# A change to a kernel

A Trainium2 kernel in Tile. Each change is traced through the code before it is run; then its result is given, and at the end why.

## The inputs

From the reference program:

~~~python
D_MODEL = 1024
BATCH = 1
SEQ = 512
DEPTH = 1
DEC_BATCH = 1
DEC_SEQ = 32
PAST_LEN = 256
CHUNK = 64
PLE_DIM = 256
EPS = 1e-6
NEG_INF = -1e30
N_HEADS_A = 16
HEAD_DIM_A = 64
ATT_WIDTH = N_HEADS_A * HEAD_DIM_A
LEFT_CHUNKS = 8
ATT_PAST = LEFT_CHUNKS * CHUNK
BAND = ATT_PAST + CHUNK
REL_CLIP = 128
SSM_EXPAND = 2
D_INNER = SSM_EXPAND * D_MODEL
SSM_HEAD_DIM = 64
N_HEADS_S = D_INNER // SSM_HEAD_DIM
N_GROUPS = 4
HEADS_PER_GROUP = N_HEADS_S // N_GROUPS
D_STATE = 128
SSM_CONV = 4
CONV_DIM = D_INNER + 2 * N_GROUPS * D_STATE
D_FF = 3 * D_MODEL
FFN_CONV = 3
IN_SIZES = (ATT_WIDTH, ATT_WIDTH, ATT_WIDTH, D_INNER, CONV_DIM, N_HEADS_S, 2 * D_MODEL)
N_IN = 3 * ATT_WIDTH + D_INNER + CONV_DIM + N_HEADS_S + 2 * D_MODEL
kernel_name = 'hybrid_streaming_band_attn_ssd_convffn_step'
~~~

The reference program's inputs, by name, type and shape:

~~~text
x_prompt: float32 [1, 512, 1024]
x_sample: float32 [1, 32, 1024]
cache_k: float32 [1, 1, 256, 16, 64]
cache_v: float32 [1, 1, 256, 16, 64]
state_ssm: float32 [1, 1, 32, 64, 128]
state_conv_ssm: float32 [1, 1, 3, 3072]
state_conv_ffn: float32 [1, 1, 2, 6144]
p_prompt: float32 [1, 1, 512, 256]
p_sample: float32 [1, 1, 32, 256]
g_mix: float32 [1, 1024]
w_in: float32 [1, 1024, 10272]
b_gate: float32 [1, 2048]
g_q: float32 [1, 64]
g_k: float32 [1, 64]
rel_bias: float32 [1, 16, 257]
conv_ssm_w: float32 [1, 4, 3072]
conv_ssm_b: float32 [1, 3072]
dt_bias: float32 [1, 32]
a_log: float32 [1, 32]
d_skip: float32 [1, 32]
g_ssm: float32 [1, 2048]
w_proj_a: float32 [1, 1024, 1024]
w_proj_b: float32 [1, 2048, 1024]
w_out: float32 [1, 1024, 1024]
g_ffn: float32 [1, 1024]
w_up: float32 [1, 1024, 6144]
ffn_conv_w: float32 [1, 3, 6144]
ffn_conv_b: float32 [1, 6144]
w_down: float32 [1, 3072, 1024]
g_ple: float32 [1, 1024]
w_ple_gate: float32 [1, 1024, 1024]
w_ple: float32 [1, 256, 1024]
~~~

## The kernel

This version passes the check below. Parts that the changes do not touch are left out, as marked.

~~~python
from collections import deque
from contextlib import ExitStack
import concourse.bass as bass
import concourse.tile as tile
from concourse import mybir
from concourse._compat import with_exitstack
from concourse.masks import make_identity
F32 = mybir.dt.float32
F32R = mybir.dt.float32r
AF = mybir.ActivationFunctionType
ALU = mybir.AluOpType
MUL, ADD, SUB, MAX, MIN = ALU.mult, ALU.add, ALU.subtract, ALU.max, ALU.min
D = 1024
SEQ = 512
SMP = 32
T = SEQ + SMP
HALF = T // 2
KD = 8
PAST = 256
NKS = PAST + SMP
NPAIR = 8
NG = 4
DFF = 3072
CONV = 3072
PLE = 256
EPS = 1e-6
NEG = -1e30
EROW = 640
XW = 3 + SEQ + 3 + SMP
UW = 2 + SEQ + 2 + SMP
C_Z, C_XS, C_B, C_C, C_DT, C_G = 3072, 5120, 7168, 7680, 8192, 8224
def dense_steps():
    def proj(g):
        return [("xbc", "B", g), ("xbc", "C", g)] + [("xbc", "x", i) for i in range(4 * g, 4 * g + 4)]
    def z(g):
        return [("z", i) for i in range(4 * g, 4 * g + 4)]
    def qkv(m):
        return [("qk", m, 0), ("qk", m, 1), ("v", m)]
# ... lines 39 to 48 left out
    def up(t):
        return [(n, i) for i in range(8 * t, 8 * t + 8) for n in ("ug", "uv")]
    def down(t):
        return [("down", t, m) for m in range(8)]
# ... lines 53 to 86 left out
def unit_order():
    return [u for st in dense_steps() for u in units_of(st)]
V_GMIX, V_GSSM, V_GFFN, V_GPLE = 0, 8, 24, 32
V_BG = 40
V_GQ, V_GK = 56, 57
V_DSK = 58
V_CW, V_CB = 74, 74 + 96
V_FW, V_FB = 194, 194 + 144
V_N = 386
@with_exitstack
def trunk(ctx: ExitStack, tc: tile.TileContext, a):
    nc = tc.nc
    V, S, G = nc.vector, nc.scalar, nc.gpsimd
    last_pe = [None]
    class Ordered:
        def _pin(self, ins):
            if last_pe[0] is not None:
                tc.add_manual_dep(ins.ins, last_pe[0].ins.name, ORDER, reason="order")
            last_pe[0] = ins
            return ins
        def matmul(self, *args, **kw):
            return self._pin(nc.tensor.matmul(*args, **kw))
        def transpose(self, *args, **kw):
            return self._pin(nc.tensor.transpose(*args, **kw))
    PE = Ordered()
    order = unit_order()
    LE = "natural_log_exp_and_others"
    ORDER = mybir.DependencyInfo(mybir.DependencyClass.NoSync, mybir.DependencyReason.DATA)
    const = ctx.enter_context(tc.tile_pool(name="const", bufs=1))
    wp = ctx.enter_context(tc.tile_pool(name="wp", bufs=1))
    ep = ctx.enter_context(tc.tile_pool(name="ep", bufs=1))
    pp = ctx.enter_context(tc.tile_pool(name="pp", bufs=1, space=bass.MemoryType.PSUM))
    dram = ctx.enter_context(tc.tile_pool(name="dram", bufs=1, space=bass.MemoryType.DRAM))
    tp = ctx.enter_context(tc.tile_pool(name="tp", bufs=1))
    sp_stack = ExitStack()
    pools = {"sp": sp_stack.enter_context(tc.tile_pool(name="sp", bufs=1))}
# ... lines 123 to 126 left out
    def slot(dt=F32, name="t", src=None):
        src = free_slots if src is None else src
        pool, i = src.popleft()
        t = pool.tile([128, T], dt, tag=f"t{i}", name=name, bufs=1)
        held[id(t)] = (t, pool, i, src)
        return t
    def done(*ts):
        for t in ts:
            _, pool, i, src = held.pop(id(t))
            src.append((pool, i))
    def eslot(name="e", dt=F32):
        return ep.tile([128, XW], dt, tag="e", name=name, bufs=6)
    def dps(name="dps"):
        return pp.tile([128, 2, 512], F32, tag="d", name=name, bufs=2)
    def sps(name="sps"):
        return pp.tile([128, 512], F32, tag="s", name=name, bufs=4)
    def spt(shape, tag, bufs):
        return pools["sp"].tile(shape, F32, tag=tag, name=tag, bufs=bufs)
    def h2(ap):
        return ap.rearrange("p (h f) -> p h f", f=HALF)
    def pv(ps, p0=0, p1=128):
        return ps[p0:p1, :, :HALF]
    def big(name):
        return const.tile([128, T], F32, tag=name, name=name)
    S.preload_act_table_set(LE)
    vec = const.tile([128, V_N], F32, name="vec")
    xt = []
    def load_x(k):
        t = slot(name="xin", src=qkv_slots)
        nc.sync.dma_start(t, a["xT"][:, k, :])
        xt.append(t)
    nc.sync.dma_start(vec[:, 0:V_BG], a["vec"][:, 0:V_BG])
    load_x(0)
    r0 = wp.tile([128, 2, 1024], F32, tag="wr", name="wr", bufs=2)
    for k, c0, c1 in ((1, 0, 256), (2, 256, 512), (4, 512, 1024)):
        for u in range(2):
            nc.sync.dma_start(r0[:, u, c0:c1], a["w"][0, :, u, c0:c1])
        while len(xt) <= k:
            load_x(len(xt))
    for k in range(5, KD):
        load_x(k)
    r1 = wp.tile([128, 2, 1024], F32, tag="wr", name="wr", bufs=2)
# ... lines 169 to 173 left out
    ctx_s = const.tile([128, 24, 3], F32, name="ctx_s")
    nc.sync.dma_start(ctx_s, a["ctx_s"])
    hb = const.tile([128, 2, 32], F32, name="hb")
    ctx_f = const.tile([128, 48, 2], F32, name="ctx_f")
    cso = const.tile([128, 24, 6], F32, name="cso")
    cfo = const.tile([128, 48, 4], F32, name="cfo")
# ... lines 180 to 189 left out
    PF = 1
    def load(j):
        if 2 * j < len(order) and j not in raws:
            r = wp.tile([128, 2, 1024], F32, tag="wr", name="wr", bufs=2)
            nc.sync.dma_start(r, a["w"][j])
            raws[j] = r
    def prep(u):
        if u >= len(order) or u in ready or u in used:
            return
        load(u // 2)
        r = raws[u // 2][:, u % 2, :]
        hi = wp.tile([128, 1024], F32R, tag="wh", name="wh", bufs=2)
        lo = wp.tile([128, 1024], F32R, tag="wl", name="wl", bufs=2)
# ... lines 203 to 209 left out
    def prep_part(u, r, c0, c1):
        hi, lo = ready[u]
        return (S.copy(hi[:, c0:c1], r[:, c0:c1]),
                V.tensor_tensor(lo[:, c0:c1], r[:, c0:c1], hi[:, c0:c1].bitcast(F32), op=SUB))
    class Joined:
        def __init__(self, *t):
            self.t = t
        def __getitem__(self, k):
            c0, c1 = k[1].start, k[1].stop
            return self.t[c0 // 512][k[0], c0 % 512 : c0 % 512 + c1 - c0]
    class Banks:
        def __init__(self, *t):
            self.t = t
        def __getitem__(self, k):
            return self.t[k[1]][k[0], k[2]]
    third = []
    def prep_third():
        third.extend(slot(F32R, n) for n in ("wh", "wh", "wl", "wl"))
        ready[2] = Joined(*third[:2]), Joined(*third[2:])
        return [prep_part(2, r1[:, 0, :], c, c + 512) for c in (0, 512)][-1]
    pos = [0]
    def next_unit(kind, k0, c0):
        u = pos[0]
        assert order[u] == (kind, k0, c0), (order[u], kind, k0, c0)
        pos[0] += 1
        for i in range(u, u + PF + 1):
            prep(i)
        used.add(u)
        return ready.pop(u)
    def mm3(ps, wh, wl, ah, al, first, last):
        for n, (w, x) in enumerate(((wh, ah), (wh, al), (wl, ah))):
            for h in range(2):
                PE.matmul(
                    ps[:, h, :HALF],
                    lhsT=w,
                    rhs=x[:, h * HALF : (h + 1) * HALF],
                    start=first and n == 0,
                    stop=last and n == 2,
                )
# ... lines 249 to 251 left out
    class Dense:
        def __init__(self):
            self.steps = dense_steps()
            self.i = 0
            self.count = 0
            self.cur = None
            self.later = []
# ... lines 259 to 271 left out
        def chunk(self):
# ... lines 273 to 286 left out
            else:
                wh, wl = c
            mm3(ps, wh, wl, *acts[n], n == 0, n == len(ch) - 1)
            self.count += 1
            if n + 1 < len(ch):
                self.cur = (ps, ch, acts, n + 1)
                return
# ... lines 294 to 296 left out
        def start(self):
            sts = self.steps[:3]
            pss = [dps() for _ in range(2)]
            ws = [next_unit(*units_of(st)[0]) for st in sts[:2]]
            pss.append(Banks(sps("dpa"), sps("dpb")))
            pos[0] += 1
            used.add(2)
            ws.append(ready.pop(2))
            seq = [(n, i) for n in range(KD) for i in range(2)] + [(n, 2) for n in range(KD)]
            for j, (n, i) in enumerate(seq):
                w = ws[i]
                o = 128 * n
                mm3(pss[i], w[0][:, o : o + 128], w[1][:, o : o + 128], *acts_of[sts[i][0]](sts[i])[n], n == 0,
# ... lines 310 to 315 left out
            for f in [xbc_evac(ps, *st[1:]) for st, ps in zip(sts, pss)]:
                f()
            self.defer(4, dt_product)
        def run(self, n):
            for _ in range(n):
                self.chunk()
        def until(self, st):
            e = self.steps.index(st)
            while self.i <= e:
                self.chunk()
        def defer(self, n, fn):
            self.later.append((self.count + n, fn))
    dense = Dense()
    def split(x):
        hi, lo = slot(F32R, "hi"), slot(F32R, "lo")
        S.copy(hi, x)
        V.tensor_tensor(lo, x, hi.bitcast(F32), op=SUB)
        return hi, lo
    last = []
    def split_g(x, g):
        hi, lo = slot(F32R, "hi"), slot(F32R, "lo")
        last[:] = (S.activation(hi, x, AF.Copy, scale=g),
                   V.scalar_tensor_tensor(lo, x, g, hi.bitcast(F32), op0=MUL, op1=SUB))
        return hi, lo
    def add_sq(acc, x, first, eng):
        if first:
            S.activation(acc, x, AF.Square)
        else:
            q = eslot("sq")
            S.activation(q[:, :T], x, AF.Square)
            eng.tensor_tensor(acc, acc, q[:, :T], op=ADD)
    def sum_parts(acc):
        hi, lo = eslot("ah", F32R), eslot("al", F32R)
        S.copy(hi[:, :T], acc)
        V.tensor_tensor(lo[:, :T], acc, hi[:, :T].bitcast(F32), op=SUB)
        return hi, lo
    def rstd_of(dst, acc, scale, after=None):
        pre = S.preload_act_table_set(LE) if after else None
        if after:
            tc.add_manual_dep(pre.ins, after[-1].ins.name, ORDER, reason="table")
        for h in range(2):
            sl = slice(h * HALF, (h + 1) * HALF)
            ps = sps("rps")
            if after:
                for n, part in enumerate(acc):
                    PE.matmul(ps[:, :HALF], lhsT=ones_r, rhs=part[:, sl], start=n == 0, stop=n == 1)
            else:
                PE.matmul(ps[:, :HALF], lhsT=ones, rhs=acc[:, sl], start=True, stop=True)
            ln = S.activation(dst[:, sl], ps[:, :HALF], AF.Ln, bias=eps, scale=scale)
            if pre is not None:
                tc.add_manual_dep(ln.ins, pre.ins.name, ORDER, reason="table")
            S.activation(dst[:, sl], dst[:, sl], AF.Exp, scale=-0.5)
    hx = []
    acc = big("acc")
    rw = [prep(u) for u in range(2)]
    for k in range(KD):
        hx.append(split_g(xt[k], vec[:, V_GMIX + k : V_GMIX + k + 1]))
        if k in (0, 1, 3):
            for u in range(2):
                part = prep_part(u, rw[u], (0, 256, 0, 512)[k], (256, 512, 0, 1024)[k])
        if k == 0:
            sq0 = S.activation(acc, xt[0], AF.Square)
            tc.add_manual_dep(sq0.ins, part[0].ins.name, ORDER, reason="order")
    last_w = prep_third()
    tc.add_manual_dep(last_w[0].ins, last[0].ins.name, ORDER, reason="order")
    nc.sync.dma_start(hb, a["hb"].unsqueeze(0).to_broadcast([128, 2, 32]))
    nc.sync.dma_start(ctx_f, a["ctx_f"])
    ones = const.tile([128, 128], F32, name="ones")
    G.memset(ones, 1.0)
    ident = const.tile([128, 128], F32, name="ident")
    make_identity(nc, ident)
    ones_r = const.tile([128, 128], F32R, name="ones_r")
    G.tensor_copy(ones_r, ones)
    bones = const.tile([128, 128], F32R, name="bones")
    G.memset(bones.bitcast(F32), 0.0)
    for j in range(0, 128, 64):
        G.tensor_copy(bones[j : j + 64, j : j + 64], ones[j : j + 64, j : j + 64])
    tri = const.tile([128, 128], F32, name="tri")
    G.affine_select(out=tri, in_=ones, pattern=[[1, 128]], compare_op=ALU.is_ge, fill=0.0,
                    base=0, channel_multiplier=-1)
    eps = const.tile([128, 1], F32, name="eps")
    G.memset(eps, EPS)
    for k in range(1, KD):
        q = eslot("sq")[:, :T]
        sq = S.activation(q, xt[k], AF.Square)
        add = V.tensor_tensor(acc, acc, q, op=ADD)
        tc.add_manual_dep(sq.ins, last_w[0].ins.name, ORDER, reason="order")
        tc.add_manual_dep(add.ins, last_w[1].ins.name, ORDER, reason="order")
    rstd = big("rstd")
    G.tensor_tensor(dtw.rearrange("p (k h) -> p k h", h=32), dtw.rearrange("p (k h) -> p k h", h=32),
                    vec[:, V_GMIX : V_GMIX + KD].unsqueeze(2).to_broadcast([128, KD, 32]), op=MUL)
    sel = const.tile([128, 32], F32, name="sel")
    for j in range(0, 128, 32):
        G.tensor_copy(sel[j : j + 32], ident[j : j + 32, j : j + 32])
    hv = const.tile([128, 138], F32, name="hv")
    hv0 = V.tensor_scalar(hv[:, 0:120], vec[:, V_CW : V_CW + 120], 0.5, None, op0=MUL)
    tc.add_manual_dep(hv0.ins, add.ins.name, ORDER, reason="order")
    V.tensor_scalar(hv[:, 120:136], vec[:, V_BG : V_BG + 16], 0.5, None, op0=MUL)
    V.tensor_scalar(hv[:, 136:137], vec[:, V_GQ : V_GQ + 1], -0.125, None, op0=MUL)
    gssm_h = const.tile([128, 16], F32, name="gssm_h")
    V.tensor_scalar(gssm_h, vec[:, V_GSSM : V_GSSM + 16], 0.5, None, op0=MUL)
    CH = 5
    tm = const.tile([128, 3, CH, 32], F32, name="tm")
    el = const.tile([128, CH, 32], F32, name="el")
    asc = dram.tile([CH, 32, 128], F32, name="asc")
    evec = dram.tile([16, EROW], F32, name="evec")
    bsc = [dram.tile([128, EROW], F32, name=f"bsc{h}", tag=f"bsc{h}") for h in range(16)]
    def dt_product():
        ps = [sps("dtp") for _ in range(2)]
        for h in range(2):
            for k in range(KD):
                j = 32 * (k % 4)
                PE.matmul(ps[h][j : j + 32, :HALF], lhsT=dtw[:, 32 * k : 32 * k + 32],
                          rhs=xt[k][:, h * HALF : (h + 1) * HALF], start=k < 4, stop=k >= 4)
        done(dtw_t, *xt)
        dtx = slot(name="dtx")
        for h in range(2):
            sl = slice(h * HALF, (h + 1) * HALF)
            V.tensor_tensor(dtx[:, sl], ps[h][:, :HALF], rstd[:, sl], op=MUL)
        dense.defer(6, lambda: dt_softplus(dtx))
    def dt_softplus(dtx):
        tps = sps("tps")
        for c in range(CH):
            q0, q1 = 128 * c, min(128 * c + 128, T)
            PE.matmul(tps[: q1 - q0, 32 * c : 32 * c + 32], lhsT=dtx[:, q0:q1], rhs=sel, start=True, stop=True)
        ws = [slot(name="dtt") for _ in range(2)]
        x, e, r, s2, p, ag = (w[:, 160 * i : 160 * i + 160].rearrange("p (c h) -> p c h", h=32)
                              for w in ws for i in range(3))
        G.memset(x[:, 4], 0.0)
        bb = hb[:, 0].unsqueeze(1)
        V.tensor_tensor(x[:, 0:4], tps[:, 0:128].rearrange("p (c h) -> p c h", h=32),
                        bb.to_broadcast([128, 4, 32]), op=ADD)
        V.tensor_tensor(x[:SMP, 4], tps[:SMP, 128:160], hb[:SMP, 0], op=ADD)
        S.activation(e, x, AF.Abs)
        S.activation(e, e, AF.Exp, scale=-1.0)
        V.tensor_scalar(r, e, 2.0, None, op0=ADD)
        V.reciprocal(r, r)
        V.tensor_tensor(e, e, r, op=MUL)
        V.tensor_tensor(s2, e, e, op=MUL)
        V.tensor_scalar(p, s2, 1.0 / 17, None, op0=MUL)
        for c in (15, 13, 11, 9, 7, 5, 3):
            V.scalar_tensor_tensor(p, p, 1.0 / c, s2, op0=ADD, op1=MUL)
        V.scalar_tensor_tensor(p, p, 1.0, e, op0=ADD, op1=MUL)
        V.tensor_scalar(x, x, 0.0, None, op0=MAX)
        dt = tm[:, 0]
        last_dt = V.scalar_tensor_tensor(dt, p, 2.0, x, op0=MUL, op1=ADD)
        ea = const.tile([128, 32], F32, name="ea")
        S.activation(ea, hb[:, 1], AF.Exp)
        V.scalar_tensor_tensor(ag, dt, -1.0, ea.unsqueeze(1).to_broadcast([128, CH, 32]), op0=MUL, op1=MUL)
        agf = ag.rearrange("p c h -> p (c h)")
        dense.defer(26, lambda: dt_sums(dtx, ws, r, dt, agf, last_dt))
    def dt_sums(dtx, ws, r, dt, agf, last_dt):
        cp = sps("cum")
        PE.matmul(cp[:, 0:128], lhsT=tri, rhs=agf[:, 0:128], start=True, stop=True)
        PE.matmul(cp[:SMP, 128:160], lhsT=tri[:SMP, :SMP], rhs=agf[:SMP, 128:160], start=True, stop=True)
        PE.matmul(cp[:, 160:288], lhsT=ones, rhs=agf[:, 0:128], start=True, stop=True)
        PE.matmul(cp[:, 288:320], lhsT=ones[:SMP], rhs=agf[:SMP, 128:160], start=True, stop=True)
        acs = tm[:, 1].rearrange("p c h -> p (c h)")
        V.tensor_copy(acs[:, 0:128], cp[:, 0:128])
        V.tensor_copy(acs[:SMP, 128:160], cp[:SMP, 128:160])
        S.activation(el.rearrange("p c h -> p (c h)"), cp[:, 160:320], AF.Exp)
        df = r.rearrange("p c h -> p (c h)")
        V.tensor_tensor(df[:, 0:128], cp[:, 160:288], acs[:, 0:128], op=SUB)
        V.tensor_tensor(df[:SMP, 128:160], cp[:SMP, 288:320], acs[:SMP, 128:160], op=SUB)
        dw = tm[:, 2].rearrange("p c h -> p (c h)")
        dtf = dt.rearrange("p c h -> p (c h)")
        for n, c0, c1 in ((128, 0, 128), (SMP, 128, 160)):
            S.activation(df[:n, c0:c1], df[:n, c0:c1], AF.Exp)
            V.tensor_tensor(dw[:n, c0:c1], df[:n, c0:c1], dtf[:n, c0:c1], op=MUL)
        fp = sps("acsf")
        for c in range(CH):
            n = min(128, T - 128 * c)
            o = 128 * c if c < 4 else 0
            t = fp if c < 4 else sps("acss")
            PE.matmul(t[:32, o : o + n], lhsT=agf[:n, 32 * c : 32 * c + 32], rhs=tri[:n, :n], start=True, stop=True)
        S.copy(dtx[0:32, 0:SEQ], fp[:32, 0:SEQ])
        S.copy(dtx[0:32, SEQ:T], t[:32, 0:SMP])
        nc.sync.dma_start(asc[0:4].rearrange("c h q -> h c q"),
                          dtx[0:32, 0:SEQ].rearrange("h (c q) -> h c q", q=128))
        nc.sync.dma_start(asc[4, :, 0:SMP], dtx[0:32, SEQ:T])
        done(dtx, *ws)
        dense.defer(4, lambda: bias_vector(last_dt))
    def bias_vector(last_dt):
        er, e0 = slot(name="er"), slot(name="e0")
        nc.sync.dma_start(er[0:16, 0:257], a["rb"])
        neg = V.tensor_scalar(er[0:16, 0:257], er[0:16, 0:257], -1.0, None, op0=MUL)
        tc.add_manual_dep(neg.ins, last_dt.ins.name, ORDER, reason="order")
        V.tensor_copy(e0[0:16, 0:383], er[0:16, 0:1].to_broadcast([16, 383]))
        nc.sync.dma_start(evec[:, 0:383], e0[0:16, 0:383])
        nc.sync.dma_start(evec[:, 383:EROW], er[0:16, 0:257])
        done(er, e0)
        for h in range(16):
            dense.defer(16 + 16 * h, lambda h=h: bias_rows(h))
    def bias_rows(h):
        nc.sync.dma_start(bsc[h], evec[h].unsqueeze(0).to_broadcast([128, EROW]))
    def toeplitz(h, n_part, off, n):
        b = bsc[h][0, off : off + n]
        return bass.AP(tensor=b.tensor, offset=b.offset, ap=[[EROW - 1, n_part], [1, n]])
    def evac_ext(ps, ext, n):
        V.tensor_tensor(ext[:, n : n + HALF], ps[:, 0, :HALF], rstd[:, 0:HALF], op=MUL)
        r = SEQ - HALF
        V.tensor_tensor(ext[:, n + HALF : n + SEQ], ps[:, 1, :r], rstd[:, HALF:SEQ], op=MUL)
        V.tensor_tensor(ext[:, 2 * n + SEQ : 2 * n + T], ps[:, 1, r:HALF], rstd[:, SEQ:T], op=MUL)
    xs = [None] * 16
    bc = {}
    tanhs = []
    def ep_xbc(ps, kind, i):
        xbc_evac(ps, kind, i)()
    def xbc_evac(ps, kind, i):
        if kind == "x":
            ti, dst = i, slot(name="xs")
            xs[i] = dst
        else:
            ti = (16 if kind == "B" else 20) + i
            dst = spt([128, T], "bc", 4)
            bc[kind, i] = dst
        ext = eslot("ext")
        G.memset(ext[:, 0:3], 0.0)
        G.tensor_copy(ext[:, 3 + SEQ : 6 + SEQ], ctx_s[:, ti, :])
        evac_ext(ps, ext, 3)
        G.tensor_copy(cso[:, ti, 0:3], ext[:, SEQ : SEQ + 3])
        G.tensor_copy(cso[:, ti, 3:6], ext[:, XW - 3 : XW])
        return lambda: xbc_conv(ext, ti, dst)
    def xbc_conv(ext, ti, dst):
        n = XW - 3
        y = eslot("cv")
        S.activation(y[:, :n], ext[:, 0:n], AF.Identity, scale=hv[:, ti : ti + 1],
                     bias=hv[:, 96 + ti : 97 + ti])
        for j in range(1, 4):
            V.scalar_tensor_tensor(y[:, :n], ext[:, j : j + n], hv[:, 24 * j + ti : 24 * j + ti + 1],
                                   y[:, :n], op0=MUL, op1=ADD)
        th = eslot("th")
        tanhs.append(S.activation(th[:, :n], y[:, :n], AF.Tanh))
        V.scalar_tensor_tensor(dst[:, 0:SEQ], th[:, 0:SEQ], 1.0, y[:, 0:SEQ], op0=ADD, op1=MUL)
        V.scalar_tensor_tensor(dst[:, SEQ:T], th[:, SEQ + 3 : n], 1.0, y[:, SEQ + 3 : n], op0=ADD, op1=MUL)
    def half_tile(name, dt=F32):
        return pools["sp"].tile([128, 4, 128], dt, tag="c", name=name, bufs=14)
    state = {}
    ssd_done = set()
    def ssd_a(g, c):
        q0 = 128 * c
        Q = 128 if c < 4 else SMP
        tk = slice(q0, q0 + Q)
        b, cc = bc["B", g], bc["C", g]
        if c == 4:
            hst = spt([128, 512], "h", 4)
            nc.sync.dma_start(hst, a["hT"][:, 512 * g : 512 * g + 512])
            state[g, "s"] = hst
        inter = c != 0
        sm = sps("cbt")
        PE.matmul(sm[:Q, 0:Q], lhsT=b[:, tk], rhs=cc[:, tk], start=True, stop=True)
        PE.transpose(sm[:Q, 128:256], b[:, tk], ident)
        cbm = sm[:, 0:128]
        V.tensor_tensor(cbm[:Q, :Q], cbm[:Q, :Q], tri[:Q, :Q], op=MUL)
        bt = spt([128, 128], "bt", 2)
        S.copy(bt[:Q], sm[:Q, 128:256])
        xp = sps("xst")
        for i in range(4):
            PE.transpose(xp[:Q, 128 * i : 128 * i + 128], xs[4 * g + i][:, tk], ident)
        dx = half_tile("dx")
        wj = half_tile("wj")
        xv = xp.rearrange("p (h f) -> p h f", f=64)
        for dst, i in ((dx, 0), (wj, 2)):
            V.tensor_tensor(dst.rearrange("p a (b f) -> p (a b) f", f=64)[:Q], xv[:Q],
                            tm[:Q, i, c, 8 * g : 8 * g + 8].unsqueeze(2).to_broadcast([Q, 8, 64]), op=MUL)
        dxf = dx.rearrange("p a b -> p (a b)")
        ms, cps = [], []
        H = 4 if c < 4 else 8
        for h0 in range(0, 8, H):
            ab = half_tile("ab").rearrange("p a b -> p (a b)")[:, 0 : H * Q].rearrange("p (h q) -> p h q", q=Q)
            src = asc[c, 8 * g + h0 : 8 * g + h0 + H, 0:Q]
            nc.sync.dma_start(ab, src.unsqueeze(0).to_broadcast([128, H, Q]))
            m = half_tile("m").rearrange("p a b -> p (a b)")[:Q, 0 : H * Q].rearrange("p (h q) -> p h q", q=Q)
            if c < 4:
                for i in range(H):
                    hd = 8 * g + h0 + i
                    S.activation(m[:, i], ab[:Q, i], AF.Relu, scale=-1.0, bias=tm[:Q, 1, c, hd : hd + 1])
            else:
                V.tensor_tensor(m, ab[:Q], tm[:Q, 1, c, 8 * g : 8 * g + 8].unsqueeze(2).to_broadcast([Q, H, Q]),
                                op=SUB)
                S.activation(m, m, AF.Relu, scale=-1.0)
            S.activation(m, m, AF.Exp, scale=-1.0)
            V.tensor_tensor(m, m, cbm[:Q, :Q].unsqueeze(1).to_broadcast([Q, H, Q]), op=MUL)
            ms += [m[:, i] for i in range(H)]
            if inter:
                S.activation(ab, ab, AF.Exp)
                G.tensor_tensor(ab, ab, cc[:, tk].unsqueeze(1).to_broadcast([128, H, Q]), op=MUL)
                cps += [ab[:, i] for i in range(H)]
        return g, c, dxf, bt, wj, ms, cps
    def ssd_b(parts):
        yps = []
        for g, c, dxf, bt, wj, ms, cps in parts:
            Q = 128 if c < 4 else SMP
            hst = state[g, "s"] if c == 4 else state.get(g)
            yp = sps("yps")
            yps.append(yp)
            def heads(lhs, k, rhs, first, last):
                for hd in hds:
                    start = first and (c < 4 or hd < 2)
                    stop = last and (c < 4 or hd >= 6)
                    p0 = 64 * (hd % 2)
                    PE.matmul(yp[p0 : p0 + 64, 128 * (hd // 2) : 128 * (hd // 2) + Q],
                              lhsT=lhs[:k, 64 * hd : 64 * hd + 64], rhs=rhs[hd], start=start, stop=stop)
            for hds in ([range(8)] if c == 4 else [range(h, h + 2) for h in range(0, 8, 2)]):
                heads(dxf, Q, ms, True, c == 0)
                if c != 0:
                    heads(hst, 128, cps, False, True)
        for (g, c, *_), yp in zip(parts, yps):
            q0 = 128 * c
            Q = 128 if c < 4 else SMP
            tk = slice(q0, q0 + Q)
            for i in range(4):
                x_ = xs[4 * g + i]
                V.scalar_tensor_tensor(x_[:, tk], x_[:, tk], vec[:, V_DSK + 4 * g + i : V_DSK + 4 * g + i + 1],
                                       yp[:, 128 * i : 128 * i + Q], op0=MUL, op1=ADD)
        for g, c, dxf, bt, wj, ms, cps in parts:
            Q = 128 if c < 4 else SMP
            hst = state[g, "s"] if c == 4 else state.get(g)
            st = sps("st")
            PE.matmul(st, lhsT=bt[:Q], rhs=wj.rearrange("p a b -> p (a b)")[:Q], start=True, stop=True)
            hn = spt([128, 512], "h", 4)
            if c != 0:
                G.tensor_tensor(hn.rearrange("p (h f) -> p h f", f=64), hst.rearrange("p (h f) -> p h f", f=64),
                                el[:, c, 8 * g : 8 * g + 8].unsqueeze(2).to_broadcast([128, 8, 64]), op=MUL)
                V.tensor_tensor(hn, hn, st, op=ADD)
            else:
                S.copy(hn, st)
            if c == 4:
                nc.sync.dma_start(a["o_hs"][:, 512 * g : 512 * g + 512], hn)
            else:
                state[g] = hn
                ssd_done.add((g, c))
                if c == 3:
                    nc.sync.dma_start(a["o_hp"][:, 512 * g : 512 * g + 512], hn)
    ssq = acc
    def ep_z(ps, i):
        assert (i // 4, 3) in ssd_done
        z = eslot("z")
        V.tensor_tensor(h2(z[:, :T]), pv(ps), h2(rstd), op=MUL)
        th = eslot("zt")
        tanhs.append(S.activation(th[:, :T], z[:, :T], AF.Tanh, scale=0.5))
        V.scalar_tensor_tensor(z[:, :T], th[:, :T], 1.0, z[:, :T], op0=ADD, op1=MUL)
        V.tensor_tensor(xs[i], xs[i], z[:, :T], op=MUL)
        add_sq(ssq, xs[i], i == 0, G)
    qk = {}
    table = []
    def do_logexp():
        pre = S.preload_act_table_set(LE)
        for t in tanhs:
            tc.add_manual_dep(pre.ins, t.ins.name, ORDER, reason="table")
        table.append(pre)
    def ep_qk(ps, m, s):
        r = eslot("qr")
        V.tensor_tensor(h2(r[:, :T]), pv(ps), h2(rstd), op=MUL)
        sq = eslot("qs")
        S.activation(sq[:, :T], r[:, :T], AF.Square)
        hi, lo = eslot("qh", F32R), eslot("ql", F32R)
        S.copy(hi[:, :T], sq[:, :T])
        G.tensor_tensor(lo[:, :T], sq[:, :T], hi[:, :T].bitcast(F32), op=SUB)
        t = slot(name="qk", src=qkv_slots)
        dense.defer(6 if pools.get("ap") else 9, lambda: qk_norm(m, s, r, hi, lo, t))
    def qk_norm(m, s, r, hi, lo, t):
        sq = eslot("qs")
        for h in range(2):
            sl = slice(h * HALF, (h + 1) * HALF)
            ps2 = sps("qn")
            PE.matmul(ps2[:, :HALF], lhsT=bones, rhs=hi[:, sl], start=True, stop=False)
            PE.matmul(ps2[:, :HALF], lhsT=bones, rhs=lo[:, sl], start=False, stop=True)
            ln = S.activation(sq[:, sl], ps2[:, :HALF], AF.Ln, bias=eps, scale=1.0 / 64)
            tc.add_manual_dep(ln.ins, table[-1].ins.name, ORDER, reason="table")
        S.activation(sq[:, :T], sq[:, :T], AF.Exp, scale=-0.5)
        gg = hv[:, 136:137] if s == 0 else vec[:, V_GK : V_GK + 1]
        V.scalar_tensor_tensor(t, r[:, :T], gg, sq[:, :T], op0=MUL, op1=MUL)
        qk["qk"[s], m] = t
        if s == 1:
            nc.sync.dma_start(a["o_k"][m], t)
    def ep_v(ps, m):
        v = eslot("v")
        V.tensor_tensor(h2(v[:, :T]), pv(ps), h2(rstd), op=MUL)
        nc.sync.dma_start(a["o_v"][m], v[:, :T])
        dense.defer(3, lambda: v_transpose(m, v))
    def v_transpose(m, v):
        ps2 = sps("vt")
        for c in range(4):
            PE.transpose(ps2[:, 128 * c : 128 * c + 128], v[:, 128 * c : 128 * c + 128], ident)
        vt = slot(name="vt", src=qkv_slots)
        S.copy(vt[:, 0:512], ps2)
        ps3 = sps("vs")
        PE.transpose(ps3[:SMP, 0:128], v[:, SEQ:T], ident)
        vs = const.tile([SMP, 128], F32, tag="vs", name="vs", bufs=3)
        S.copy(vs, ps3[:SMP, 0:128])
        qk["v", m] = vt
        qk["s", m] = vs
    def apt(shape, tag, bufs):
        return pools["ap"].tile(shape, F32, tag=tag, name=tag, bufs=bufs)
    def softmax(P, L, B, n):
        nm, sm, rs = (apt([128, 1], "sm", 16) for _ in range(3))
        V.tensor_tensor_reduce(out=P, in0=L, in1=B, scale=1.0, scalar=3e38, op0=ADD, op1=MIN,
                               accum_out=nm[:n])
        S.activation(P, P, AF.Exp, scale=-1.0, bias=nm[:n], accum_out=sm[:n])
        V.reciprocal(rs[:n], sm[:n])
        V.tensor_scalar(P, P, rs[:n], None, op0=MUL)
    att = {}
    bias = {}
    def att_load(m):
        if m not in att:
            att[m] = slot(name="at", src=at_slots)
        if m % 2 == 0:
            bs = qk["bs", m] = apt([128, NKS], "bs", 1)
            for p in range(2):
                ck = qk["ck", m + p] = apt([128, PAST], "ck", 2)
                nc.sync.dma_start(ck, a["ck"][m + p])
                cv = qk["cv", m + p] = apt([128, 2, 128], "cv", 2)
                nc.sync.dma_start(cv, a["cv"][m + p])
            for j in range(4):
# ... lines 731 to 738 left out
    def lo_tiles():
        for hi in range(2):
            t = pools["ap"].tile([128, 512], F32R, tag=f"klz{hi}", name=f"klz{hi}", bufs=1)
            G.memset(t.bitcast(F32), 0.0)
            klz.append(t)
    def stack(m, hi):
        q, k = qk["q", m], qk["k", m]
        def st(n, tag):
            return pools["ap"].tile([128, n], F32R, tag=tag, name=tag, bufs=1)
# ... lines 748 to 757 left out
    def att_a(m, i):
        q, k = qk["q", m], qk["k", m]
        if i < 0:
            L = sps("Ls")
# ... lines 762 to 767 left out
            P = apt([128, NKS], "Ps", 1)
# ... lines 769 to 773 left out
        for hi in range(2):
            L = sps("L")
# ... lines 776 to 779 left out
        for hi in range(2):
            P = apt([128, 512], "P", 4)
# ... lines 782 to 784 left out
    def att_b(m, i, Ps):
        if i < 0:
            P = Ps[0]
# ... lines 788 to 805 left out
    def att_c(parts):
        O = sps("O")
        for m, i, pts in parts:
            if i < 0:
                pt = pts[0]
# ... lines 811 to 823 left out
            for j in range(i + 1):
                for hi in range(2):
                    p0 = 64 * hi
                    PE.matmul(O[p0 : p0 + 64, q0 : q0 + 128], lhsT=vt[:, 128 * j + p0 : 128 * j + p0 + 64],
                              rhs=pts[hi][:, 128 * j : 128 * j + 128], start=j == 0, stop=j == i)
        m, i, _ = parts[-1]
        S.copy(att[m][:, 128 * i - 128 : 128 * i + 128], O[:, 0:256])
        if parts[0][1] < 0:
            for w in range(2):
                if m + w not in att:
# ... lines 834 to 837 left out
    def do_ssd_end():
        nc.sync.dma_start(a["o_cs"], cso)
        sp_stack.close()
        atp = ctx.enter_context(tc.tile_pool(name="atp", bufs=1, reuse_waits="tile"))
        at_slots.extend((atp, i) for i in range(41, 49))
        pools["stack"] = ExitStack()
        pools["ap"] = pools["stack"].enter_context(tc.tile_pool(name="ap", bufs=1, reuse_waits="tile"))
    rs = []
    def do_att_end():
        pools["stack"].close()
        tp2 = ctx.enter_context(tc.tile_pool(name="tp2", bufs=1, reuse_waits="tile"))
        free_slots.extend(qkv_slots)
        qkv_slots.clear()
        free_slots.extend((tp2, i) for i in range(49, 62))
    gate = {}
    def ep_gate(ps, m, i):
        t = slot(name="g", src=qkv_slots if qkv_slots else free_slots)
        held[id(t)] = held[id(t)][:3] + (free_slots,)
        V.tensor_tensor(h2(t), pv(ps), h2(rstd), op=MUL)
        tanhs.append(S.activation(t, t, AF.Tanh, scale=0.5, bias=hv[:, 120 + 8 * i + m : 121 + 8 * i + m]))
        gate[i, m] = t
        if i == 1:
            V.scalar_tensor_tensor(t, t, 1.0, rs[0], op0=ADD, op1=MUL)
            if m == 7:
                for p in hx:
                    done(*p)
                done(rs[0])
    ah = []
    def acts_pa(st):
        if st[1] == 0:
            for j in range(8):
                held[id(att[j])] = held[id(att[j])][:3] + (free_slots,)
                ah.append(split(att[j]))
                done(att[j])
        return ah
    def ep_pa(ps, m):
        t = gate[0, m]
        V.scalar_tensor_tensor(h2(t), h2(t), 1.0, pv(ps), op0=ADD, op1=MUL)
        if m == 7:
            for p in ah:
                done(*p)
            rs.append(slot(name="rssm"))
            sp2 = sum_parts(ssq)
            dense.defer(4, lambda: rstd_of(rs[0], sp2, 0.25 / 2048, tanhs))
    yh = []
    def acts_pb(st):
        if st[1] == 0:
            for i in range(16):
                yh.append(split_g(xs[i], gssm_h[:, i : i + 1]))
                held[id(xs[i])] = held[id(xs[i])][:3] + (free_slots,)
                done(xs[i])
        return yh
    mh = []
    def ep_pb(ps, m):
        t = gate[1, m]
        V.tensor_tensor(h2(t), h2(t), pv(ps), op=MUL)
        V.tensor_tensor(t, t, gate[0, m], op=ADD)
        hi, lo = slot(F32R, "mh"), slot(F32R, "ml")
        S.activation(hi, t, AF.Copy, scale=0.5)
        V.scalar_tensor_tensor(lo, t, 0.5, hi.bitcast(F32), op0=MUL, op1=SUB)
        mh.append((hi, lo))
        done(t, gate[0, m])
        if m == 7:
            for p in yh:
                done(*p)
    x = []
    xh = []
    def acts_out(st):
        if st[1] == 0:
            for j in range(8):
                t = slot(name="x")
                nc.sync.dma_start(t, a["xT"][:, j, :])
                x.append(t)
        return mh
    def ep_out(ps, m):
        V.tensor_tensor(h2(x[m]), h2(x[m]), pv(ps), op=ADD)
        xh.append(split_g(x[m], vec[:, V_GFFN + m : V_GFFN + m + 1]))
        add_sq(acc, x[m], m == 0, V)
        if m == 7:
            for p in mh:
                done(*p)
            sp2 = sum_parts(acc)
            dense.defer(7, lambda: rstd_of(rstd, sp2, 1.0 / D, tanhs))
    def conv_up(ps, i):
        ext = eslot("uext")
# ... lines 923 to 935 left out
    mid = {}
    gelus = []
    def ep_ug(ps, i):
        n = UW - 2
        yg = mid[i] = conv_up(ps, i)
        gelus.append(S.activation(yg[:, :n], yg[:, :n], AF.Gelu_apprx_tanh))
    def ep_uv(ps, i):
        n = UW - 2
        yg = mid[i]
        yv = conv_up(ps, i + 24)
        me = eslot("me")
        V.tensor_tensor(me[:, 0:SEQ], yg[:, 0:SEQ], yv[:, 0:SEQ], op=MUL)
        V.tensor_tensor(me[:, SEQ:T], yg[:, SEQ + 2 : n], yv[:, SEQ + 2 : n], op=MUL)
        mid[i] = split(me[:, :T])
        if i == 23:
            for p in xh:
                done(*p)
            for k in range(2):
                t = slot(name="pt")
                nc.sync.dma_start(t, a["pT"][:, k, :])
                pt_raw.append(t)
            nc.sync.dma_start(a["o_cf"], cfo)
    xp = []
    def ep_down(ps, t, m):
        V.tensor_tensor(h2(x[m]), h2(x[m]), pv(ps), op=ADD)
        if t == 2:
            xp.append(split_g(x[m], vec[:, V_GPLE + m : V_GPLE + m + 1]))
            add_sq(acc, x[m], m == 0, V)
        if m == 7:
            for i in range(8 * t, 8 * t + 8):
                done(*mid[i])
    pt_raw = []
    ph = []
    pw = []
    def acts_pw(st):
        if st[1] == 0:
            for t in pt_raw:
                ph.append(split(t))
                done(t)
        return ph
    parts = []
    def ep_pw(ps, m):
        t = slot(name="pw")
        S.copy(h2(t), pv(ps))
        pw.append(t)
        if m == 0:
            parts.append(sum_parts(acc))
        if m == 7:
            dense.defer(4, lambda: rstd_of(rstd, parts[0], 1.0 / D, gelus))
    def ep_final(ps, m):
        t = eslot("pg")
        V.tensor_tensor(h2(t[:, :T]), pv(ps), h2(rstd), op=MUL)
        S.activation(t[:, :T], t[:, :T], AF.Tanh, scale=0.5)
        V.scalar_tensor_tensor(t[:, :T], t[:, :T], 1.0, pw[m], op0=ADD, op1=MUL)
        V.scalar_tensor_tensor(x[m], t[:, :T], 0.5, x[m], op0=MUL, op1=ADD)
        nc.sync.dma_start(a["o_y"][m], x[m])
    def last_gate():
        t, m = eslot("pg"), 7
        pss = [sps("gps") for _ in range(2)]
        w = next_unit(*units_of(("gate", m))[0])
        for h in range(2):
            sl = slice(h * HALF, (h + 1) * HALF)
            for n in range(KD):
                wh, wl = (v[:, 128 * n : 128 * n + 128] for v in w)
                for i, (l, r) in enumerate(((wh, xp[n][0]), (wh, xp[n][1]), (wl, xp[n][0]))):
                    PE.matmul(pss[h][:, :HALF], lhsT=l, rhs=r[:, sl], start=n == i == 0,
                              stop=n == KD - 1 and i == 2)
            V.tensor_tensor(t[:, sl], pss[h][:, :HALF], rstd[:, sl], op=MUL)
            S.activation(t[:, sl], t[:, sl], AF.Tanh, scale=0.5)
            V.scalar_tensor_tensor(t[:, sl], t[:, sl], 1.0, pw[m][:, sl], op0=ADD, op1=MUL)
            V.scalar_tensor_tensor(x[m][:, sl], t[:, sl], 0.5, x[m][:, sl], op0=MUL, op1=ADD)
            nc.sync.dma_start(a["o_y"][m][:, sl], x[m][:, sl])
    for k in ("xbc", "z", "qk", "v", "ga", "gb"):
        acts_of[k] = lambda st: hx
    for k in ("ug", "uv"):
        acts_of[k] = lambda st: xh
    acts_of.update({
        "pa": acts_pa, "pb": acts_pb, "out": acts_out, "pw": acts_pw, "gate": lambda st: xp,
        "down": lambda st: [mid[8 * st[1] + i] for i in range(8)],
    })
    epilogue.update({
        "xbc": ep_xbc, "z": ep_z, "qk": ep_qk, "v": ep_v,
        "ga": lambda ps, m: ep_gate(ps, m, 0), "gb": lambda ps, m: ep_gate(ps, m, 1),
        "pa": ep_pa, "pb": ep_pb, "out": ep_out, "ug": ep_ug, "uv": ep_uv, "down": ep_down,
        "pw": ep_pw, "gate": ep_final,
    })
    dense.start()
    dense.until(("xbc", "x", 3))
    dense.run(6)
    dense.run(16)
    prev = None
    for n in range(16):
        g, c = divmod(n, 4)
        nxt = [ssd_a(g, i) for i in ((4, 0), (1,), (2,), (3,))[c]]
        fa, fb = ((10, 9), (8, 8), (8, 7), (8, 7))[c]
        dense.run(fa)
        if prev is not None:
            ssd_b(prev)
        prev = nxt
        dense.run(fb)
        if n == 11:
            for m in (0, 3):
                dense.later.append((8 * dense.steps.index(("qk", m, 0)), do_logexp))
    ssd_b(prev)
    do_ssd_end()
    FILL = {(0, -1): (2, 2), (0, 0): (3, 1), (0, 1): (1, 3), (0, 2): (2, 3), (0, 3): (2, 4),
            (1, 0): (4, 3), (1, 1): (3, 4), (1, 2): (4, 3), (1, 3): (1, 3)}
    cs = []
    todo = [(m, i) for m in range(NPAIR) for i in range(-1 + m % 2, 4)]
    prev = None
    lo_tiles()
    att_load(0)
    stack(0, 0)
    stack(0, 1)
    dense.run(11)
    for st in todo + [None]:
        if st is not None:
            if st[1] == 1 and st[0] + 1 < NPAIR:
                att_load(st[0] + 1)
            nxt = st + (att_a(*st),)
            if st[1] == 3 and st[0] + 1 < NPAIR:
                stack(st[0] + 1, 0)
                stack(st[0] + 1, 1)
        fa, fb = FILL[prev[0] % 2, prev[1]] if prev else FILL[0, -1]
        if prev is not None and prev[0] >= 6:
            fb += 1
        dense.run(fa)
        if prev is not None:
            pts = att_b(*prev)
            dense.run(fb)
            cs.append((prev[0], prev[1], pts))
            if prev[1] in (1, 3):
                att_c(cs)
                cs = []
        prev = nxt
    do_att_end()
    while dense.i < len(dense.steps) - 1:
        dense.chunk()
    last_gate()
    assert pos[0] == len(order)
def pack(inp):
    import numpy as np
    f = {k: np.asarray(v) for k, v in inp.items()}
    w = {k: f[k][0] for k in ("w_in", "w_proj_a", "w_proj_b", "w_out", "w_up", "w_down", "w_ple_gate", "w_ple")}
    units = []
    for kind, k0, c0 in unit_order():
        if kind == "w_ple":
            b = w[kind][:, c0 : c0 + 512].reshape(2, 128, 4, 128).transpose(1, 2, 0, 3)
        else:
            b = w[kind][128 * k0 : 128 * k0 + 1024, c0 : c0 + 128].reshape(8, 128, 128).transpose(1, 0, 2)
        units.append(b.reshape(128, 1024))
    wu = np.stack(units).reshape(-1, 2, 128, 1024).transpose(0, 2, 1, 3)
    def feat(t, n):
        return t.reshape(n, 128).T
    def toks(p, s, n):
        return np.concatenate([p, s], 0).T.reshape(n, 128, T).transpose(1, 0, 2)
    cw = f["conv_ssm_w"][0]
    fw = f["ffn_conv_w"][0]
    vec = np.concatenate(
        [feat(f["g_mix"][0], 8), feat(f["g_ssm"][0], 16), feat(f["g_ffn"][0], 8), feat(f["g_ple"][0], 8),
         feat(f["b_gate"][0], 16), np.tile(f["g_q"][0], 2)[:, None], np.tile(f["g_k"][0], 2)[:, None],
         feat(np.repeat(f["d_skip"][0], 64), 16)]
        + [feat(cw[i], 24) for i in range(4)] + [feat(f["conv_ssm_b"][0], 24)]
        + [feat(fw[i], 48) for i in range(3)] + [feat(f["ffn_conv_b"][0], 48)], 1)
    assert vec.shape[1] == V_N
    ck, cv = f["cache_k"][0, 0], f["cache_v"][0, 0]
    out = {
        "w": wu,
        "vec": vec,
        "xT": toks(f["x_prompt"][0], f["x_sample"][0], 8),
        "pT": toks(f["p_prompt"][0, 0], f["p_sample"][0, 0], 2),
        "w_dt": w["w_in"][:, C_DT : C_DT + 32].reshape(8, 128, 32).transpose(1, 0, 2),
        "hb": np.stack([f["dt_bias"][0], f["a_log"][0]]),
        "ctx_s": f["state_conv_ssm"][0, 0].T.reshape(24, 128, 3).transpose(1, 0, 2),
        "ctx_f": f["state_conv_ffn"][0, 0].T.reshape(48, 128, 2).transpose(1, 0, 2),
        "rb": f["rel_bias"][0][:, ::-1],
        "hT": f["state_ssm"][0, 0].reshape(2048, 128).T,
        "ck": ck.reshape(PAST, 1024).T.reshape(8, 128, PAST),
        "cv": cv.reshape(2, 128, 8, 128).transpose(2, 1, 0, 3),
    }
    return {k: np.ascontiguousarray(v) for k, v in out.items()}
_OUTS = {
    "o_y": (8, 128, T), "o_k": (8, 128, T), "o_v": (8, 128, T), "o_hp": (128, 2048), "o_hs": (128, 2048),
    "o_cs": (128, 24, 6), "o_cf": (128, 48, 4),
}
def unpack(r):
    import numpy as np
    def tok(t):
        return t.transpose(2, 0, 1).reshape(T, 1024)
    y, k, v = tok(r["o_y"]), tok(r["o_k"]), tok(r["o_v"])
    hp, hs = (r[n].T.reshape(1, 1, 32, 64, 128) for n in ("o_hp", "o_hs"))
    cs = r["o_cs"].transpose(2, 1, 0).reshape(6, 3072)
    cf = r["o_cf"].transpose(2, 1, 0).reshape(4, 6144)
    out = (y[None, :SEQ], y[None, SEQ:],
           k[:SEQ].reshape(1, 1, SEQ, 16, 64), v[:SEQ].reshape(1, 1, SEQ, 16, 64), hp,
           cs[None, None, :3], cf[None, None, :2],
           k[SEQ:].reshape(1, 1, SMP, 16, 64), v[SEQ:].reshape(1, 1, SMP, 16, 64), hs,
           cs[None, None, 3:], cf[None, None, 2:])
    return tuple(np.ascontiguousarray(t) for t in out)
def kernel(**inputs):
    import concourse.bacc as _bacc
    import concourse.tile as _tile
    from concourse.bass_utils import run_bass_kernel_spmd as _run
    nc = _bacc.Bacc("TRN2", target_bir_lowering=False, num_devices=1)
    packed = pack(inputs)
    arrays, aps = {}, {}
    for name, arr in packed.items():
        arrays["in_" + name] = arr
        aps[name] = nc.dram_tensor("in_" + name, arr.shape, mybir.dt.from_np(arr.dtype), kind="ExternalInput").ap()
    for name, shape in _OUTS.items():
        aps[name] = nc.dram_tensor("out_" + name, shape, F32, kind="ExternalOutput").ap()
# ... lines 1147 to 1151 left out
~~~

## The check

Each version is built for the chip and then run in the instruction-level simulator with its race detector on. The run must end, and the outputs must be finite and agree with the reference within bounds. A version can fail by a data race, a semaphore race, a deadlock, NaN or inf, wrong values, a read of memory that it has not written, or a refusal by the build. The simulator fills memory that was never written with NaN and refuses most reads of bytes that still belong to an earlier tile. Tile gives a tile its slot at its first write; tiles of one tag take their slots in the order in which the code first writes them, while other ready work may be reordered; a deadlock over slots is found when the kernel is built. The race detector takes semaphore waits and drains, with what follows from them, as order. Queue order serves between TensorE's matmuls and transposes, except in the row-tile case below; on another engine it does not order a compute instruction's write after an earlier compute instruction's read, whatever the distance. It also counts as data races, when nothing orders them, two engines on one PSUM bank and 32-partition quadrant, reads included; two matmuls from different row tiles of one tiling mode into one bank and quadrant; and two Pool instructions in which different Q7 cores both read or both write the same 16 partitions, the cores being counted from each operand's start partition. A wait on an engine's compute instruction covers its earlier compute instructions. Most reads of SBUF or PSUM bytes last written under another tensor's name are refused, padding included.

## Change 1, to the kernel above

~~~diff
--- before.py
+++ after.py
@@ -432,7 +432,7 @@
         for h in range(2):
             sl = slice(h * HALF, (h + 1) * HALF)
             V.tensor_tensor(dtx[:, sl], ps[h][:, :HALF], rstd[:, sl], op=MUL)
-        dense.defer(6, lambda: dt_softplus(dtx))
+        dense.defer(8, lambda: dt_softplus(dtx))
     def dt_softplus(dtx):
         tps = sps("tps")
         for c in range(CH):
@@ -463,7 +463,7 @@
         S.activation(ea, hb[:, 1], AF.Exp)
         V.scalar_tensor_tensor(ag, dt, -1.0, ea.unsqueeze(1).to_broadcast([128, CH, 32]), op0=MUL, op1=MUL)
         agf = ag.rearrange("p c h -> p (c h)")
-        dense.defer(26, lambda: dt_sums(dtx, ws, r, dt, agf, last_dt))
+        dense.defer(34, lambda: dt_sums(dtx, ws, r, dt, agf, last_dt))
     def dt_sums(dtx, ws, r, dt, agf, last_dt):
         cp = sps("cum")
         PE.matmul(cp[:, 0:128], lhsT=tri, rhs=agf[:, 0:128], start=True, stop=True)
@@ -628,6 +628,8 @@
                 x_ = xs[4 * g + i]
                 V.scalar_tensor_tensor(x_[:, tk], x_[:, tk], vec[:, V_DSK + 4 * g + i : V_DSK + 4 * g + i + 1],
                                        yp[:, 128 * i : 128 * i + Q], op0=MUL, op1=ADD)
+        if len(parts) > 1:
+            dense.run(3)
         for g, c, dxf, bt, wj, ms, cps in parts:
             Q = 128 if c < 4 else SMP
             hst = state[g, "s"] if c == 4 else state.get(g)
@@ -1032,13 +1034,13 @@
         if prev is not None:
             ssd_b(prev)
         prev = nxt
-        dense.run(fb)
+        dense.run(fb - 3 if c == 1 else fb)
         if n == 11:
             for m in (0, 3):
                 dense.later.append((8 * dense.steps.index(("qk", m, 0)), do_logexp))
     ssd_b(prev)
     do_ssd_end()
-    FILL = {(0, -1): (2, 2), (0, 0): (3, 1), (0, 1): (1, 3), (0, 2): (2, 3), (0, 3): (2, 4),
+    FILL = {(0, -1): (2, 2), (0, 0): (3, 1), (0, 1): (1, 3), (0, 2): (3, 4), (0, 3): (2, 2),
             (1, 0): (4, 3), (1, 1): (3, 4), (1, 2): (4, 3), (1, 3): (1, 3)}
     cs = []
     todo = [(m, i) for m in range(NPAIR) for i in range(-1 + m % 2, 4)]
~~~

### Trace

1. The hunks in diff order:
 - `dt_product` defers `dt_softplus` by 8 chunks instead of 6. That moves the reads of `dtx`, the `tps` bank, two slots and the writes of `tm[:, 0]`.
 - `dt_softplus` defers `dt_sums` by 34 instead of 26. That moves the writes of `tm[:, 1]`, `tm[:, 2]`, `el` and `asc`.
 - `ssd_b` gains `dense.run(3)` between the y update and the state update when `len(parts) > 1`.
 - The main loop runs `fb - 3` for c == 1.
 - `FILL` changes (0,2) to (3,4) and (0,3) to (2,2).

2. Where does a deferred function run? `defer` stores `self.count + n`. In `chunk`, the printed tail is `mm3(...)`, `self.count += 1`, `if n + 1 < len(ch):`, `self.cur = ...`, `return`. On this path nothing follows the increment, so a due function is called before it. The comparison stands in lines 273 to 286 or in `begin`, both left out. Taking the plain meaning of a stored count, a function stored for count c runs at the head of the call that begins with count c.

3. Call the count at the end of `start` zero. `self.defer(4, dt_product)` is due at 4, the head of the fifth call. Inside it the count is still 4, so `dt_softplus` is due at 4 + 8 = 12. Inside that, `dt_sums` is due at 12 + 34 = 46, the head of call 47. Before the change the numbers were 4, 10 and 36.

4. How many calls precede the first `ssd_a`? `start` does the first three steps, and `proj(0)` lists B, C, x0, x1, x2, x3. `until(("xbc", "x", 3))` then runs x1, x2 and x3. Each takes KD = 8 chunks, agreeing with `8 * dense.steps.index(...)`, so 24 calls. `dense.run(6)` and `dense.run(16)` add 22. The sum is 46 calls, whose head counts are 0 to 45. The order in `dense_steps` is partly left out. A step of another kind before x3 would add calls, but no printed line shows one.

5. Does that order agree with the passing assertion in `ep_z`? With 24 chunks in `start`, the first `ssd_a` comes at 70. One group takes 19 + 16 + 15 + 15 = 65, and `ssd_b` for (0,3) follows ten later, at 145. Three `proj` groups end at 144 and the first z step at 152, after 145. The count of 70 fits.

6. So is `dt_sums` emitted before its readers? For n = 0 the loop executes `nxt = [ssd_a(g, i) for i in (4, 0)]` after 46 calls, and only then `dense.run(10)`, whose first call has head count 46. In the old version 36 lay ten calls earlier. In the new one both `ssd_a(0, 4)` and `ssd_a(0, 0)` are written in the program before `dt_sums`.

7. What do those two read? `wj` multiplies by `tm[:Q, 2, c, ...]`, whose only writer is `dw` in `dt_sums`. The Relu bias and the subtraction read `tm[:Q, 1, c, ...]`, written only by `acs` there. `ab` is loaded from `asc[c, ...]`, written only by the two stores at the end of `dt_sums`. Tile takes dependencies from the order in which the code accesses a tile, so a reader traced first gets no wait on a later writer. `tm` has its slot from `dt` in `dt_softplus`, but those two planes hold nothing. `asc` has not been written at all.

8. Can queue order or reordering rescue this? The later write must follow the earlier read, so the dependency points the wrong way. The reads fall on unwritten bytes on every schedule.

9. Does `dense.run(3)` break `ssd_b`? Only `prev` of n = 0 has two parts, consumed at n = 1, where c == 1, so 8 + 3 + 5 equals the old 16. For n = 5, 9 and 13 the loop runs three chunks fewer with no addition, because `prev` there is also the two-part list made at c == 0. Correcting that: c == 0 returns (4, 0) for every g, so n = 5, 9, 13 also run the three inside `ssd_b`, and the sums hold.

10. In that `ssd_b`, `hst`, `bt`, `wj` and `el` remain live across the three chunks. `el` is written by then, since `dt_sums` ran during n = 0. No new operand appears.

11. `FILL`: old (2,3) + (2,4) is 11, new (3,4) + (2,2) is 11. Two chunks move before `att_b` of step 3; no index changes. The attention bodies are partly left out, and nothing printed turns on them.

12. Weighing: the retimed `dt_sums` is one call too late for the first two `ssd_a` parts. The remaining doubt is the unseen comparison and step order. The forecast is a read of `tm` planes 1 and 2 and of `asc` before anything has written them; NaN in the values would be the downstream form of the same fault.

Verdict before the run: it reads memory that it has not written, or goes out of bounds (chance of passing: 17 in 100).

### Result

The version read memory that it had not written, or went out of bounds.

~~~text
RuntimeError: Attempt to read data for sbuf tensor tm_243 (id: 66) accessed memory that's uninitialized
~~~

## Trying a fix

Steps 3, 6 and 7 hold. The message's `tm_243` (id 66) is `tm`; it names neither plane nor count. `dt_sums` falls due at 4 + 8 + 34 = 46, likely one call late; 30 gives 42, keeping `dt_softplus` at 12.

~~~diff
--- before.py
+++ after.py
@@ -464,5 +464,5 @@
         V.scalar_tensor_tensor(ag, dt, -1.0, ea.unsqueeze(1).to_broadcast([128, CH, 32]), op0=MUL, op1=MUL)
         agf = ag.rearrange("p c h -> p (c h)")
-        dense.defer(34, lambda: dt_sums(dtx, ws, r, dt, agf, last_dt))
+        dense.defer(30, lambda: dt_sums(dtx, ws, r, dt, agf, last_dt))
     def dt_sums(dtx, ws, r, dt, agf, last_dt):
         cp = sps("cum")
~~~

At 42 `dt_sums` is written before `ssd_a(0, 4)` and `ssd_a(0, 0)`, four counts inside the 46 calls, yet six later than the old 36. Its slots are returned earlier than in the failing build, so space gets no tighter. `bias_rows(15)` comes at 302, ahead of its likely use. The left-out count comparison and a fault hidden behind the first, in `dense.run(3)` or `FILL`, remain; both seem unlikely. Chance of passing: 87 in 100.

The patched version passed the check.

The pass confirms that 42 is early enough; no run tried 43 to 45, and it was not run on a chip. The patch cures the fault: the planes and `asc` are written before their readers. It gives up four of the eight chunks added to the `dt_sums` deferral. By the same count, putting the `dt_softplus` deferral back to 6 instead gives 4 + 6 + 34 = 44, which should also serve; that was not run. The one-call margin and the seat of the count comparison rested on left-out lines.

## Why change 1 failed

The deciding rule is this: Tile orders accesses as the code traces them, so a reader traced before its writer gets no wait on it, and the simulator refuses most unwritten reads, these of `tm` included. Before the change, the shorter deferrals placed the writer ten calls ahead of its first readers.

By the code, a chip would be harmed too: `wj`, the decay factors and the `asc` broadcast would use leftover bytes. No chip run was made.

The trace in hindsight. Steps 3, 4, 6 and 7 decided it, and their counts hold on recount.

Two statements are false, both in step 9. "Only `prev` of n = 0 has two parts": c == 0 returns two parts for every group, so n = 0, 4, 8 and 12 do. For the same reason it is false that n = 5, 9 and 13 run three chunks fewer "with no addition". The same step corrects both, and the chunk sums stand.

Steps 2 and 4 rested on left-out lines: the comparison that fires deferred functions and the order in `dense_steps`; step 5's agreement assumed that order too. The result supports that 46 is too late, and the pass that 42 is early enough. The patched version keeps the deferral of 8, `dense.run(3)` with `fb - 3`, and the `FILL` change, so together they brought no fault that the check finds.

To carry over. When a deferred producer is delayed, add up the whole chain of defer counts and compare it with the calls emitted before its first reader. An equal count is already too late here, because the function, by the reading in step 2, fires at the head of the next call.
